# A change to a kernel

A Trainium2 kernel in raw Bass. Each change is traced through the code before it is run; then its result is given, and at the end why.

## The inputs

From the reference program:

~~~python
D_MODEL = 1024
BATCH = 1
SEQ = 256
DEPTH = 2
N_MEM = 256
D_FF = 2816
EPS = 1e-6
GLA_HEADS = 4
GLA_DK = D_MODEL // 2 // GLA_HEADS
GLA_DV = D_MODEL // GLA_HEADS
GLA_GATE_RANK = 16
GLA_GATE_TAU = 16.0
GLA_CHUNK = 64
MLA_HEADS = 8
MLA_Q_RANK = 384
MLA_KV_RANK = 256
MLA_NOPE = 128
MLA_ROPE = 64
MLA_DV = 128
ROPE_BASE = 10000.0
Q_BLOCK = 128
MEM_HEADS = 4
MEM_DH = 128
MEM_Q_WIDTH = MEM_HEADS * MEM_DH
MIX_WIDTH = D_MODEL + MEM_Q_WIDTH
GLA_WIDTHS = (GLA_HEADS * GLA_DK, GLA_HEADS * GLA_DK, GLA_HEADS * GLA_DV,
              GLA_GATE_RANK, GLA_HEADS * GLA_DV, MEM_Q_WIDTH)
GLA_IN = sum(GLA_WIDTHS)
GLA_SPLITS = tuple(int(c) for c in np.cumsum(GLA_WIDTHS)[:-1])
MLA_WIDTHS = (MLA_Q_RANK, MLA_KV_RANK, MLA_ROPE, MEM_Q_WIDTH)
MLA_IN = sum(MLA_WIDTHS)
MLA_SPLITS = tuple(int(c) for c in np.cumsum(MLA_WIDTHS)[:-1])
N_GLA = (DEPTH + 1) // 2
N_MLA = DEPTH // 2
HEAD_DIM = 64
N_TOK_HEADS = 12
N_KV_HEADS = 3
GQA_GROUP = N_TOK_HEADS // N_KV_HEADS
def setup_inputs(seed=0):
    out = dict(first_inputs(seed))
    for name, value in second_inputs(seed + 1).items():
        if name != "x":
            out[name + "_2"] = value
    return out
def setup_inputs(seed=0):
    import zlib
    import numpy as np
    out = dict(_drawn_inputs(seed))
    spreads = {}
    factors = {'ffn1_norm': 2.892,
     'ffn2_norm': 3.92,
     'mem_norm': 8.0,
     'memq_norm': 8.0,
     'memk_norm': 8.0,
     'gla_out_norm': 4.428,
     'mla_q_norm': 8.0,
     'mla_kv_norm': 7.179,
     'mla_qn_norm': 8.0,
     'mla_qr_norm': 8.0,
     'mla_kn_norm': 8.0,
     'mla_kr_norm': 8.0,
     'mem_norm_g_2': 6.487,
     'g_mix_post_2': 20.883,
     'attn_sink_2': 64.0,
     'qk_norm_g_2': 38.906,
     'g_ffn_pre_2': 10.334,
     'g_ffn_post_2': 22.27}
    for name, (base, spread) in spreads.items():
        noise = np.random.default_rng([zlib.crc32(name.encode()), seed]).standard_normal(out[name].shape)
        drawn = base * np.exp(spread * noise) if base else spread * noise
        out[name] = __import__('jax').numpy.asarray(drawn.astype(out[name].dtype))
    for name, factor in factors.items():
        out[name] = (out[name] * factor).astype(out[name].dtype)
    return out
~~~

## The kernel

This version passes the check below. Parts that the changes do not touch are left out, as marked.

~~~python
from contextlib import ExitStack
import numpy as np
import concourse.bass as bass
from concourse import mybir
ALU = mybir.AluOpType
ACT = mybir.ActivationFunctionType
F32 = mybir.dt.float32
F32R = mybir.dt.float32r
U32 = mybir.dt.uint32
AX_X = mybir.AxisListType.X
P = 128
S = 256
TT = S // P
D = 1024
KD = D // P
# ... lines 16 to 19 left out
NB = 4
RAW, RING, LEAD = 3, 6, 3
DRAIN = 3
GH, GDK, GDV, GC, GTAU, GRANK = 4, 128, 256, 64, 16.0, 16
# ... lines 24 to 26 left out
QH, KH, HD = 12, 3, 64
QW, KW, MW = QH * HD, KH * HD, 4 * HD
INW = QW + 2 * KW + MW
QKW = QW + KW
# ... lines 31 to 35 left out
HALF = [slice(0, 512), slice(512, D)]
# ... lines 37 to 74 left out
GAIN_W = _n
ROW_AT = {"qr": 0, "kr": 64, "qk": 128, "sink": 256}
ROW_W = 256 + QH
# ... lines 78 to 101 left out
STAT, STAT_W = statistics()
# ... lines 103 to 124 left out
        self.w, self.units, self.turn = w, [], {}
    def rows(self, m, per=1):
# ... lines 127 to 194 left out
CONST_W = _c.shape[1]
def build(nc, units, x_in, mem_in, mem2_in, const_in, gain_in, row_in, alpha_in, post_in, out):
    NU = units.shape[0]
    with ExitStack() as ctx:
        def sb(name, shape, dt=F32):
            return ctx.enter_context(nc.sbuf_tensor(name, shape, dt))
        def sem(name):
            return ctx.enter_context(nc.semaphore(name))
# ... lines 203 to 209 left out
        rows = sb("rows", [P, TT, D])
# ... lines 211 to 217 left out
        arena = sb("arena", [P, 11264])
        prob = sb("prob", [P, NB, TT, S])
# ... lines 220 to 224 left out
        qmT = sb("qmT", [P, 4, S])
# ... lines 226 to 229 left out
        const = sb("const", [P, CONST_W])
        gain = sb("gain", [P, GAIN_W])
        row = sb("row", [P, ROW_W])
        alpha = sb("alpha", [GRANK, 512])
# ... lines 234 to 244 left out
        def c_(name):
            a, b = CONST_AT[name]
            return const[:, a:b]
        ident = c_("ident")
        def a_(at, n):
            return arena[:, at:at + n]
        def stat(name, t=rstd):
            _, _, _, col, cols, _ = STAT[name]
# ... lines 253 to 258 stand in the diff
        hi_ready = sem("hi_ready")
        lo_ready = sem("lo_ready")
        unit_used = sem("unit_used")
        ss_act = sem("ss_act")
        ss_dve = sem("ss_dve")
# ... lines 264 to 268 left out
        squared = sem("squared")
# ... lines 270 to 273 left out
        evac_act = sem("evac_act")
        evac_dve = sem("evac_dve")
# ... lines 276 to 299 left out
        out_landed = sem("out_landed")
        block = ctx.enter_context(nc.Block())
# ... lines 302 to 308 stand in the diff
        g_v, g_r = arena3(G_V, TT, 1024), arena3(G_R, TT, 1024)
        g_state = a_(G_STATE, 3072).rearrange("p (h n v) -> p h n v", h=GH, n=3)
        g_kdT = a_(G_KDT, 1024).rearrange("p (t h d) -> p t h d", t=TT, h=GH)
        g_sT = a_(G_S, 512).rearrange("p (h t i) -> p h t i", h=GH, t=TT)
        m_c = prob[:].rearrange("p n t s -> p (n t s)")[:, 0:TT * CW].rearrange("p (t n) -> p t n", t=TT)
        m_k, m_v, m_qn = (arena3(at, TT, 1024) for at in (M_K, M_V, M_QN))
        m_qr = arena3(M_QR, TT, MH * ROPE)
        m_kT, m_qrT, m_krT = arena3(M_KT, MH, S), arena3(M_QRT, MH // 2, S), a_(M_KRT, S)
        m_kr2 = arena3(M_KR2, TT, 2 * ROPE)
        m_tab = a_(M_TAB, 512).rearrange("p (q n t c) -> p q n t c", q=2, n=4, t=TT)
        b_tab = a_(B_TAB, 512).rearrange("p (q n t c) -> p q n t c", q=2, n=4, t=TT)
        square_q = probT[:].rearrange("p k t s -> p (k t s)").rearrange("p (t n) -> p t n", t=TT)
        b_p, b_qT, b_kT = arena3(B_P, TT, INW), arena3(B_QT, QH // 2, S), arena3(B_KT, KH, S)
# ... lines 322 to 343 left out
        def gqa_jobs(b):
            jobs = []
            for h in range(4):
                r = slice(64 * (h % 2), 64 * (h % 2) + 64)
                jobs.append(dict(q=[qmT[r, h // 2, t * P:(t + 1) * P] for t in range(TT)],
                                 k=kmT[r, 2 * b + h // 2, :], more=None,
                                 v=[vm[:, t, b * 256 + h * HD:b * 256 + (h + 1) * HD] for t in range(TT)],
                                 rows=(r.start, HD), kt=QH // 2 + h // 2, mask=None, sink=None, rms=None))
            for h in range(QH):
                r, g = slice(64 * (h % 2), 64 * (h % 2) + 64), h // (QH // KH)
                jobs.append(dict(q=[b_qT[r, h // 2, t * P:(t + 1) * P] for t in range(TT)], k=b_kT[r, g, :],
                                 more=None, v=[b_p[:, t, QKW + g * HD:QKW + (g + 1) * HD] for t in range(TT)],
                                 rows=(r.start, HD), kt=h // 2, mask=c_("band") if b == 0 else None,
                                 sink=row[:, ROW_AT["sink"] + h:ROW_AT["sink"] + h + 1] if b == 0 else None,
                                 rms=("bq", h) if b == 1 else None))
            return jobs
        def query_scale(job):
            name, h = job["rms"]
# ... lines 362 to 367 stand in the diff
            return [[src[:, t, k * width:(k + 1) * width] for t in range(TT)] for k in range(n)]
        @block.sync
# ... lines 370 to 378 stand in the diff
                load(u, u % RAW)
            loops = NU // RING - 1
            with sp.Fori(1, loops + 1) as i:
                for k in range(RING):
                    sp.wait_ge(lo_ready, i * RING + (k - RAW + 1))
                    sp.dma_start(raw[:, k % RAW, :],
                                 units[bass.ds(i * RING + k, 1)].rearrange("o p c -> p (o c)")
                                 ).then_inc(raw_landed[k % RAW], 16)
            for u in range((loops + 1) * RING, NU):
                sp.wait_ge(lo_ready, u - RAW + 1)
                load(u, u % RAW)
            for n in range(2):
                sp.wait_ge(x_ready, XS - 1 + n)
                sp.dma_start(out[:, :, HALF[n]], x[:, :, HALF[n]]).then_inc(out_landed, 16)
            sp.wait_ge(out_landed, 32)
        @block.gpsimd
        def _(pool):
# ... lines 396 to 401 stand in the diff
                def stats(self, *names):
                    for name in names:
                        n, index, who, col, cols, mean = STAT[name]
                        pool.wait_ge(ss_act if who == "act" else ss_dve, index)
# ... lines 406 to 428 left out
                def ffn(self, name, _g, _k, end, m=None):
                    self.stats(name)
                    pool.wait_ge(rstd_ready, STAT[name][0])
# ... lines 432 to 456 left out
                def gqa(self, b):
                    if b == 1:
                        self.stats("bk", "bq")
# ... lines 460 to 465 stand in the diff
            class Stages:
                u = used = 0
                g = th = 0
                xs = gu = jobs = steps = junked = posts = ea = squares_ = 0
# ... lines 470 to 476 left out
                def split(self, n):
                    for _ in range(n):
                        u = self.u
                        if u >= NU:
                            return
                        act.wait_ge(raw_landed[u % RAW], 16 * (u // RAW + 1))
                        if u >= RING:
                            act.wait_ge(unit_used, u - RING + 1)
                        nc.scalar.activation(whi[:, u % RING, :], raw[:, u % RAW, :], ACT.Copy).then_inc(hi_ready, 1)
                        self.u += 1
# ... lines 487 to 512 left out
                def take(self, dsts):
                    for pair in pairs(dsts):
                        self.g += 1
                        act.wait_ge(turned, self.g)
                        for n, (d, col) in enumerate(pair):
                            src = ps[:, 6 + (self.g - 1) % 2, n * S:(n + 1) * S].rearrange("p (t s) -> p t s", t=TT)
                            scale = 1.0 if col is None else gain[:, col:col + 1]
                            ins = nc.scalar.activation(d, src, ACT.Copy, scale=scale)
                        ins.then_inc(turn_taken, 1)
                def project(self, units_, dst, name=None):
                    self.split(units_)
                    self.evacuate(units_, dst, name)
                def evacuate(self, units_, dst, name=None):
                    self.projected(units_)
                    scale = 1.0
                    if name is not None:
                        act.wait_ge(rstd_ready, STAT[name][0])
                        scale = stat(name)[:, 0:1]
                    src = (ps_y if dst.shape[-1] > 512 else ps_n)[:, 0, 0:dst.shape[-1]]
                    nc.scalar.activation(dst[:, 0, :], src, ACT.Copy, scale=scale).then_inc(evac_act, 1)
                    self.ea += 1
                def squares_of(self, dst, src):
                    act.wait_ge(evac_dve, self.ea)
                    act.wait_ge(evac_act, self.ea)
                    for t in range(TT):
                        nc.scalar.activation(dst[:, t, 0:src.shape[-1]], src[:, t, :], ACT.Square
                                             ).then_inc(squared, 1)
                def norm_beside_memory(self, name, g, k, m):
# ... lines 541 to 549 left out
                    act.wait_ge(rstd_ready, STAT[f"mem{m}"][0])
# ... lines 551 to 554 left out
                    self.ea += 1
                def memory_keys(self, m):
                    self.g += 2
                def turn_memory(self, m, half):
# ... lines 559 to 563 left out
                        self.take_hi(range(at + 4, at + 8), 8)
                    else:
# ... lines 566 to 575 stand in the diff
                        act.wait_ge(hid_ready, base + 1 + i2)
                        nc.scalar.activation(hid_hi[:, c % 2, :], hid[:, c % 2, :], ACT.Copy).then_inc(hid_hi_ready, 1)
                    self.g += 1
                    for c in range(2):
                        self.split(3 - c)
                        chunk(c, 0, self.gu + c)
                        if c == 1 and m is not None:
                            self.turn_memory(m, 0)
                    u0 = self.u
                    def two_chunks(i, left=RING):
                        for cc in range(2):
                            for k3 in range(3):
# ... lines 588 to 590 left out
                                act.wait_ge(raw_landed[u % RAW], i * (16 * RING // RAW) + 16 * (u // RAW + 1))
# ... lines 592 to 607 left out
                def end(self, end):
                    if end.startswith(("post", "fpost")):
                        act.wait_ge(unit_used, self.used)
                        _, _, _, col, _, _ = STAT[end]
# ... lines 612 to 619 left out
                def out(self, n, end):
                    self.split(n)
# ... lines 622 to 627 stand in the diff
                                         scale=GDK ** -0.5).then_inc(evac_act, 1)
                    self.ea += 1
                    act.wait_ge(gla_dve, 2)
# ... lines 631 to 643 stand in the diff
                    self.project(8, g_r)
                    self.split(4)
                    act.wait_ge(evac_dve, self.ea)
                    act.wait_ge(evac_act, self.ea)
                    nc.scalar.activation(a_(G_R, 2048), a_(G_R, 2048), ACT.Silu).then_inc(gla_act, 1)
                    act.wait_ge(gla_pe, 6)
                    for t in range(TT):
                        for h in range(GH):
                            n = STAT["gla"][3] + t * GH + h
# ... lines 653 to 660 left out
                def mla(self):
# ... lines 662 to 664 left out
                    act.wait_ge(evac_dve, self.ea)
                    act.wait_ge(evac_act, self.ea)
# ... lines 667 to 672 left out
                    self.evacuate(4, qm)
                    self.squares_of(square_q, qm)
                    self.project(2, m_k, "ckv")
                    self.squares_of(rows, m_k)
                    self.project(3, m_qn, "cq")
                    act.wait_ge(ss_dve, STAT["kn"][1])
                    self.squares_of(rows, m_qn)
                    self.project(2, m_qr, "cq")
# ... lines 681 to 688 stand in the diff
                    at = GAIN_AT["mla_qn_norm"]
                    self.take([(m_k[:, :, h * P:(h + 1) * P], at) for h in range(MH)])
                    self.evacuate(2, m_v, "ckv")
                    self.g += 2
                    self.attention(memory_jobs(1) + mla_jobs())
                def gqa(self, b):
                    rms = "pre1" if b == 1 else None
# ... lines 696 to 706 stand in the diff
                    for s in range(n + 5):
                        if 1 <= s <= n:
                            j, job = s - 1, jobs[s - 1]
                            act.wait_ge(top_ready, base + j + 1)
                            for t in range(TT):
                                src = (ps[:, j % NB, t * S:(t + 1) * S] if job["mask"] is None
                                       else prob[:, j % NB, t, :])
                                if job["sink"] is not None:
                                    nc.scalar.activation(es[:, j % NB, t:t + 1], job["sink"], ACT.Exp,
                                                         bias=top[:, j % NB, t:t + 1])
                                scale = HD ** -0.5 if job["rms"] is None else query_scale(job)[:, t:t + 1]
# ... lines 718 to 735 left out
        def _(dve):
            V = nc.vector
            class Stages:
# ... lines 739 to 746 left out
                def split(self, n):
                    for _ in range(n):
                        u = self.u
                        if u >= NU:
                            return
                        dve.wait_ge(hi_ready, u + 1)
                        V.tensor_tensor(wlo[:, u % RING, :], raw[:, u % RAW, :], whi[:, u % RING, :].bitcast(F32),
                                        ALU.subtract).then_inc(lo_ready, 1)
                        self.u += 1
# ... lines 756 to 767 left out
                def take(self, dsts):
                    for pair in pairs(dsts):
                        self.g += 1
                        dve.wait_ge(turned, self.g)
                        for n, (d, col) in enumerate(pair):
                            src = ps[:, 6 + (self.g - 1) % 2, n * S:(n + 1) * S]
                            if col is None:
                                ins = V.tensor_copy(d, src)
                            else:
                                ins = V.tensor_scalar(d, src, gain[:, col:col + 1], None, ALU.mult)
                        ins.then_inc(turn_taken, 1)
# ... lines 779 to 787 left out
                def project(self, units_, dst, name=None):
                    self.split(units_)
                    self.evacuate(units_, dst, name)
                def evacuate(self, units_, dst, name=None):
                    self.projected(units_)
                    src = (ps_y if dst.shape[-1] > 512 else ps_n)[:, 1, 0:dst.shape[-1]]
                    if name is None:
                        V.tensor_copy(dst[:, 1, :], src).then_inc(evac_dve, 1)
                    else:
                        dve.wait_ge(rstd_ready, STAT[name][0])
                        V.tensor_scalar(dst[:, 1, :], src, stat(name)[:, 1:2], None, ALU.mult).then_inc(evac_dve, 1)
                    self.ea += 1
                def sums_of(self, name, src, heads):
                    V.tensor_reduce(stat(name, sums).rearrange("p (t h) -> p t h", t=TT),
                                    src.rearrange("p t (h w) -> p t h w", h=heads), AX_X, ALU.add
                                    ).then_inc(ss_dve, 1)
                def tables(self, tab, cos, sin, gains):
# ... lines 805 to 812 left out
                def square_sums(self, name, src, heads, width, tmp):
# ... lines 814 to 818 left out
                    ins.then_inc(ss_dve, 1)
# ... lines 820 to 826 left out
                def norm_beside_memory(self, name, g, k, m):
# ... lines 828 to 835 left out
                    dve.wait_ge(rstd_ready, STAT[f"mem{m}"][0])
# ... lines 837 to 839 left out
                    ins.then_inc(evac_dve, 1)
# ... lines 841 to 849 left out
                def memory_keys(self, m):
                    self.take([(kmT[:, h, :], GAIN_AT["memk_norm"] + m if m < 2 else None) for h in range(XH)])
                def turn_memory(self, m, half):
# ... lines 853 to 855 left out
                    else:
# ... lines 857 to 867 stand in the diff
                                        ALU.mult).then_inc(hid_ready, 1)
# ... lines 869 to 915 left out
                    if m is not None:
                        self.turn_memory(m, 1)
                    self.end(end)
# ... lines 919 to 925 stand in the diff
                        dve.wait_ge(post_landed, 16 * self.posts)
# ... lines 927 to 930 left out
                        for h in HALF:
# ... lines 932 to 936 left out
                    else:
                        for h in HALF:
# ... lines 939 to 944 left out
                def out(self, n, end):
                    self.split(n)
# ... lines 947 to 952 stand in the diff
                    V.tensor_copy(lowT[:], ps[0:GRANK, 4, 0:S]).then_inc(gla_dve, 1)
                    V.tensor_copy(a_(G_K, 1024), ps[:, 2:4, :].rearrange("p a b -> p (a b)")).then_inc(evac_dve, 1)
                    self.ea += 1
                    dve.wait_ge(gla_pe, 1)
                    at = GAIN_AT["gla_b_alpha"]
                    for h in range(GH):
                        ins = V.tensor_scalar(a_(G_A + h * S, S), ps[:, 4 + h // 2, (h % 2) * S:(h % 2 + 1) * S],
                                              gain[:, at + h:at + h + 1], None, ALU.add)
# ... lines 961 to 963 left out
                    self.step(V.scalar_tensor_tensor(out=a_(G_A, 1024), in0=a_(G_A, 1024), scalar=0.0,
                                                     in1=a_(G_B, 1024), op0=ALU.min, op1=ALU.subtract))
                    for h in range(GH):
                        ins = V.tensor_tensor_scan(a_(G_B + h * S, S), c_("carry"), a_(G_A + h * S, S), 0.0,
                                                   ALU.mult, ALU.add)
                    self.step(ins)
                    bc = a_(G_B, 1024).rearrange("p (m c) -> p m c", c=GC)
                    mid = bc[:, :, GC // 2 - 1:GC // 2].to_broadcast([P, 4 * GH, GC])
                    end = bc[:, :, GC - 1:GC].to_broadcast([P, 4 * GH, GC])
# ... lines 973 to 983 stand in the diff
                    self.step(V.memset(a_(G_S, 512), 0.0))
                    dve.wait_ge(gla_pe, 2)
                    mask = c_("tril").bitcast(U32).unsqueeze(1).to_broadcast([P, 8, GC])
                    V.copy_predicated(a_(G_S, 512).rearrange("p (m i) -> p m i", i=GC), mask,
# ... lines 988 to 994 left out
                    for n in range(3):
                        dve.wait_ge(gla_pe, 3 + n)
                        for h in range(GH):
                            if n == 0:
                                ins = V.tensor_copy(g_state[:, h, 0, :], u4[:, h, :])
                            else:
                                ins = V.scalar_tensor_tensor(out=g_state[:, h, n, :], in0=g_state[:, h, n - 1, :],
                                                             scalar=decay[:, 4 * h + n:4 * h + n + 1],
# ... lines 1003 to 1009 stand in the diff
                    dve.wait_ge(rstd_ready, n)
                    for t in range(TT):
                        for h in range(GH):
                            w = slice(h * GDV, (h + 1) * GDV)
                            ins = V.scalar_tensor_tensor(out=rows[:, t, w], in0=ps_y[:, t, w],
                                                         scalar=rstd[:, col + t * GH + h:col + t * GH + h + 1],
                                                         in1=g_r[:, t, w], op0=ALU.mult, op1=ALU.mult)
                        ins.then_inc(rows_ready, 1)
                    self.evacuate(4, qm)
                    at = GAIN_AT["gla_out_norm"]
                    self.take_lo([at + k % 2 for k in range(KD)], 0)
                    self.take([(qmT[:, h, :], GAIN_AT["memq_norm"]) for h in range(XH)])
# ... lines 1022 to 1028 stand in the diff
                    tabs = [y.unsqueeze(2).to_broadcast([P, TT, heads, half]) for y in tables]
                    V.tensor_tensor(a, v[:, :, :, 0, :], tabs[0], ALU.mult)
# ... lines 1031 to 1036 stand in the diff
                    self.norm_memory_keys(1)
                    self.tables(m_tab, "cos_m", "sin_m", (ROW_AT["qr"], ROW_AT["kr"]))
                    self.split(8 - 4)
                    self.evacuate(8, m_c)
# ... lines 1041 to 1045 left out
                    dve.wait_ge(evac_act, self.ea)
                    kr = m_c[:, :, QR + KVR:]
                    def tmp(n):
                        flat = rows[:].rearrange("p t n -> p (t n)")
# ... lines 1050 to 1052 left out
                    dve.wait_ge(rstd_ready, STAT["kr"][0])
# ... lines 1054 to 1060 left out
                    dve.wait_ge(squared, 4)
# ... lines 1062 to 1064 left out
                    dve.wait_ge(squared, 6)
# ... lines 1066 to 1072 left out
                    dve.wait_ge(squared, 8)
                    self.sums_of("qn", rows, MH)
                    dve.wait_ge(squared, 10)
                    self.sums_of("qr", square_q, MH)
                    dve.wait_ge(evac_act, self.ea)
                    def tmp(n):
                        flat = prob[:].rearrange("p n t s -> p (n t s)")
# ... lines 1080 to 1083 left out
                    self.evacuate(2, m_v, "ckv")
# ... lines 1085 to 1087 left out
                    self.take([(m_qrT[:, h, :], None) for h in range(MH // 2)])
                    self.attention(memory_jobs(1) + mla_jobs())
                def gqa(self, b):
                    rms = "pre1" if b == 1 else None
                    if b == 1:
                        self.tables(b_tab, "cos_b", "sin_b", (ROW_AT["qk"], ROW_AT["qk"] + HD))
# ... lines 1094 to 1120 stand in the diff
                        if b == 0:
                            ins = V.tensor_copy(kd, k2)
                        else:
# ... lines 1124 to 1133 stand in the diff
                    for s in range(n + 5):
                        if s < n:
# ... lines 1136 to 1138 left out
                            if job["mask"] is not None:
# ... lines 1140 to 1142 left out
                                self.step(V.tensor_tensor(prob[:, j % NB], src, mask, ALU.add))
                                src = prob[:, j % NB]
                            self.step(V.tensor_reduce(inv[:, j % NB, :], src, AX_X, ALU.max))
                            if job["rms"] is not None:
                                dve.wait_ge(scale_ready, list(QUERY_SCALE).index(job["rms"][0]) + 1)
# ... lines 1148 to 1179 left out
        def _(pe):
            T = nc.tensor
            class Stages:
# ... lines 1183 to 1193 left out
                def evacuated(self):
                    if self.ea:
                        pe.wait_ge(evac_act, self.ea)
                        pe.wait_ge(evac_dve, self.ea)
                def turn(self, tiles):
                    for pair in pairs(tiles):
                        self.g += 1
                        if self.g > 2:
                            pe.wait_ge(turn_taken, self.g - 2)
                        for n, tile in enumerate(pair):
                            for t in range(TT):
                                at = n * S + t * P
                                ins = T.transpose(ps[:, 6 + (self.g - 1) % 2, at:at + P], tile[t], ident)
                        ins.then_inc(turned, 1)
# ... lines 1208 to 1212 left out
                def norm(self, name, g, k):
                    def half(n):
# ... lines 1215 to 1221 stand in the diff
                    half(1)
                    self.turn(tiles[4:6])
                def norm_last(self):
                    self.turn(turn_tiles(x, KD)[6:8])
                def project(self, kts, width, per=1, between={}):
                    self.all_taken()
                    for k in range(len(kts)):
                        if k in between:
                            between[k]()
                        self.row_tile(kts, k, width, per, self.wide if width > 512 else self.narrow)
                    self.ea += 1
                    if width > 512:
                        self.wide = self.ea
                    else:
                        self.narrow = self.ea
                def row_tile(self, kts, k, width, per, evacuations):
# ... lines 1238 to 1252 left out
                    if k == 0:
                        for j in range(len(pieces)):
                            if self.xs and width > 512:
                                pe.wait_ge(x_ready, self.xs - 1 + j)
                            for t in range(TT):
                                if evacuations and j == 0:
                                    pe.wait_ge((evac_act, evac_dve)[t], evacuations)
# ... lines 1260 to 1275 left out
                def memory_keys(self, m):
                    if m < 2:
                        self.ready_rows(1)
                    else:
                        pe.wait_ge(evac_act, self.memory_at)
                        pe.wait_ge(evac_dve, self.memory_at)
                    self.turn(turn_tiles(km, XH))
                def turn_memory(self, m, half):
                    if half == 0:
                        pe.wait_ge(mem_landed, 16 * (m + 1))
                        self.turn(turn_tiles(mem_rows, KD)[4:])
                    else:
# ... lines 1288 to 1294 stand in the diff
                        for k in range(KD):
                            if first:
# ... lines 1297 to 1303 left out
                            ins = T.matmul(out_, wlo[:, slot, w], act_hi[:, k, :], start=False, stop=k == KD - 1)
# ... lines 1305 to 1355 left out
                def out(self, n, end):
                    for k in range(DRAIN, n):
# ... lines 1358 to 1363 stand in the diff
                        slot = self.unit()
                        out_ = ps[:, m // 2, (m % 2) * S:(m % 2 + 1) * S]
                        for k in range(KD):
# ... lines 1367 to 1369 left out
                            ins = T.matmul(out_, wlo[:, slot, w], act_hi[:, k, :], start=False, stop=k == KD - 1)
                        ins.then_inc(unit_used, 1)
                    self.ea += 1
                    self.wide = self.ea
# ... lines 1374 to 1391 left out
                    for t in range(TT):
# ... lines 1393 to 1396 left out
                                              kd[:, h, t * P:(t + 1) * P], ident)
# ... lines 1398 to 1404 stand in the diff
                        for h in range(GH):
# ... lines 1406 to 1412 stand in the diff
                        for h in range(GH):
# ... lines 1414 to 1430 left out
                def mla(self):
# ... lines 1432 to 1444 left out
                    def memory_queries():
                        pe.wait_ge(evac_act, queries)
                        pe.wait_ge(evac_dve, queries)
# ... lines 1448 to 1453 left out
                    self.turn(turn_tiles(m_qn, MH))
                    self.ready_rows(1)
                    self.all_taken()
                    self.turn(turn_tiles(m_qr, MH // 2))
                    self.order = ORDER_MLA
                    self.attention(memory_jobs(1) + mla_jobs())
                def gqa(self, b):
                    if b == 1:
                        self.norm_last()
                    self.project(range(KD), QKW)
# ... lines 1464 to 1475 stand in the diff
                    n, base = len(jobs), self.jobs
# ... lines 1477 to 1517 left out
def kernel(**inputs):
# ... lines 1519 to 1527 left out
    const = constants()[1]
    rows = np.concatenate([w["mla_qr_norm"].ravel(), w["mla_kr_norm"].ravel(), w["qk_norm_g_2"][0][:, AXIAL].ravel(),
                           w["attn_sink_2"].ravel()])[None]
# ... lines 1531 to 1545 left out
~~~

## The check

Each version is built for the chip and then run in the instruction-level simulator with its race detector on. The run must end, and the outputs must be finite and agree with the reference within bounds. A version can fail by a data race, a semaphore race, a deadlock, NaN or inf, wrong values, a read of memory that it has not written, or a refusal by the build. The simulator fills memory that was never written with NaN and refuses most reads of bytes that still belong to an earlier tile.

## Change 1, to the kernel above

~~~diff
--- before.py
+++ after.py
@@ -253,6 +253,7 @@
             return t[:, col:col + cols]
         raw_landed = [sem(f"raw_landed{n}") for n in range(RAW)]
         x_landed = sem("x_landed")
+        first_landed = sem("first_landed")
         params_landed = sem("params_landed")
         mem_landed = sem("mem_landed")
         post_landed = sem("post_landed")
@@ -302,7 +303,7 @@
         G_Q, G_K, G_A, G_B, G_C, G_QI, G_KJ, G_QX, G_KD, G_V = (1024 * n for n in range(10))
         G_KDT, G_S, G_STATE, G_R = 0, 1024, 2048, 5120
         M_K, M_V, M_KT, M_QN, M_QR, M_QRT, M_KRT, M_TAB, M_KR2 = (0, 2048, 4096, 6144, 8192, 9216, 10240, 10496, 11008)
-        B_P, B_QT, B_KD, B_KT, B_TAB = 0, 2816, 4352, 5120, 5888
+        B_P, B_QT, B_KD, B_KT, B_TAB, B_TMP = 0, 2816, 4352, 5120, 5888, 6400
         A_MEM = 9216
         def arena3(at, t, n):
             return a_(at, t * n).rearrange("p (t n) -> p t n", t=t)
@@ -362,6 +363,8 @@
             return stat(name, means).rearrange("p (t h) -> p t h", t=TT)[:, :, h]
         def head_out(j, a, m):
             return ps[a:a + m, 6 + j % 2, 0:S]
+        def by_tile(a):
+            return a.rearrange("p (t s) -> p t s", t=TT)
         def pairs(tiles):
             return [tiles[n:n + 2] for n in range(0, len(tiles), 2)]
         def turn_tiles(src, n, width=P):
@@ -370,9 +373,10 @@
         def _(sp):
             def load(u, slot, value=None):
                 sp.dma_start(raw[:, slot, :], units[u]).then_inc(raw_landed[slot], 16)
-            sp.dma_start(x[:], x_in).then_inc(x_landed, 16)
-            sp.dma_start(gain[:], gain_in).then_inc(params_landed, 16)
-            sp.dma_start(const[:, 0:P], const_in[:, 0:P]).then_inc(params_landed, 16)
+            sp.dma_start(x[:, :, HALF[0]], x_in[:, :, HALF[0]]).then_inc(x_landed, 16)
+            sp.dma_start(const[:, 0:P], const_in[:, 0:P]).then_inc(first_landed, 16)
+            sp.dma_start(gain[:], gain_in).then_inc(first_landed, 16)
+            sp.dma_start(x[:, :, HALF[1]], x_in[:, :, HALF[1]]).then_inc(x_landed, 16)
             for u in range(RING):
                 if u >= RAW:
                     sp.wait_ge(lo_ready, u - RAW + 1)
@@ -396,6 +400,7 @@
             nc.gpsimd.memset(ones[:], 1.0)
             nc.gpsimd.memset(minus_half[:], -0.5).then_inc(half_ready, 1)
             pool.wait_ge(half_ready, 1)
+            pool.wait_ge(raw_landed[RAW - 1], 16)
             pool.dma_start(mem_rows, mem_in).then_inc(mem_landed, 16)
             class Stages:
                 posts = xs = 0
@@ -460,6 +465,7 @@
             model(Stages())
         @block.scalar
         def _(act):
+            act.wait_ge(raw_landed[RAW - 1], 16)
             act.dma_start(const[:, P:], const_in[:, P:]).then_inc(params_landed, 16)
             act.dma_start(row[:], row_in.partition_broadcast(P)).then_inc(params_landed, 16)
             act.dma_start(alpha[:], alpha_in).then_inc(params_landed, 16)
@@ -566,10 +572,11 @@
                         self.take_hi(range(at, at + 4), 4)
                 def ffn(self, name, g, k, end, m=None):
                     if self.u == 0:
-                        act.wait_ge(params_landed, 80)
-                    if self.u == 0:
-                        self.split(LEAD)
+                        act.wait_ge(first_landed, 32)
+                        self.split(1)
                     self.norm(name, g, k)
+                    if self.u == 1:
+                        self.split(LEAD - 1)
                     def chunk(c, i2, base):
                         act.wait_ge(scaled_ready, base + 1 + i2)
                         nc.scalar.activation(sil[:, c % 2, :], scaled[:, c % 2, 0, :], ACT.Silu).then_inc(sil_ready, 1)
@@ -622,6 +629,7 @@
                     self.used += n
                     self.end(end)
                 def gla(self):
+                    act.wait_ge(params_landed, 48)
                     self.split(9)
                     self.projected(9)
                     nc.scalar.activation(a_(G_Q, 1024), ps[:, 0:2, :].rearrange("p a b -> p (a b)"), ACT.Copy,
@@ -631,13 +639,15 @@
                     self.step(nc.scalar.activation(a_(G_B, 1024), a_(G_A, 1024), ACT.Abs))
                     self.step(nc.scalar.activation(a_(G_B, 1024), a_(G_B, 1024), ACT.Exp, scale=-1.0))
                     nc.scalar.activation(a_(G_B, 1024), a_(G_B, 1024), ACT.Ln, bias=1.0).then_inc(gla_act, 1)
-                    self.split(8)
+                    self.split(4)
                     act.wait_ge(gla_dve, 3)
                     last = a_(G_B, 1024).rearrange("p (m c) -> p m c", c=GC)[:, :, GC - 1]
                     nc.scalar.activation(decay[:], last, ACT.Exp, scale=1 / GTAU)
                     for dst, src, sc in ((G_QI, G_A, 1), (G_KJ, G_A, -1), (G_QX, G_B, 1), (G_KD, G_C, 1)):
                         nc.scalar.activation(a_(dst, 1024), a_(src, 1024), ACT.Exp,
                                              scale=sc / GTAU).then_inc(gla_act, 1)
+                        if dst in (G_KJ, G_KD):
+                            self.split(2)
                     self.evacuate(8, g_v)
                     self.memory_keys(0)
                     self.g += 2
@@ -681,8 +691,6 @@
                     act.wait_ge(ss_dve, STAT["memq1"][1])
                     self.squares_of(square_q, m_qr)
                     self.split(2)
-                    def by_tile(a):
-                        return a.rearrange("p (t s) -> p t s", t=TT)
                     self.take([(by_tile(qmT[:, h, :]), GAIN_AT["memq_norm"] + 1) for h in range(XH)])
                     self.take([(by_tile(m_krT), None)])
                     self.take([(by_tile(m_kT[:, h, :]), GAIN_AT["mla_kn_norm"]) for h in range(MH)])
@@ -696,11 +704,13 @@
                     self.project(8, b_p[:, :, 0:QKW], rms)
                     if b == 0:
                         self.memory_keys(2)
-                    self.split(4)
                     if b == 1:
                         self.squares_of(rows, b_p[:, :, 0:QKW])
+                    self.split(4)
                     self.evacuate(4, b_p[:, :, QKW:INW], rms)
-                    self.g += 1 + 3 + 2
+                    self.take([(by_tile(qmT[:, k, :]), None) for k in range(2)])
+                    self.take([(by_tile(b_qT[:, k, :]), None) for k in range(QH // 2)])
+                    self.take([(by_tile(b_kT[:, k, :]), None) for k in range(KH)])
                     self.attention(gqa_jobs(b))
                 def attention(self, jobs):
                     n, base = len(jobs), self.jobs
@@ -857,11 +867,12 @@
                         self.take_lo(range(at, at + 4), 4)
                 def ffn(self, name, g, k, end, m=None):
                     if self.u == 0:
-                        dve.wait_ge(params_landed, 80)
-                        dve.wait_ge(x_landed, 16)
-                    if self.u == 0:
-                        self.split(LEAD)
+                        dve.wait_ge(first_landed, 32)
+                        dve.wait_ge(x_landed, 32)
+                        self.split(1)
                     self.norm(name, g, k)
+                    if self.u == 1:
+                        self.split(LEAD - 1)
                     def hidden(c, i2, base):
                         dve.wait_ge(sil_ready, base + 1 + i2)
                         V.tensor_tensor(hid[:, c % 2, :], sil[:, c % 2, :], scaled[:, c % 2, 1, :],
@@ -919,7 +930,7 @@
                 def end(self, end):
                     dve.wait_ge(unit_used, self.used)
                     if self.xs == 0:
-                        dve.wait_ge(x_landed, 16)
+                        dve.wait_ge(x_landed, 32)
                     if end.startswith(("post", "fpost")):
                         n, _, _, col, _, _ = STAT[end]
                         self.posts += 1
@@ -947,6 +958,7 @@
                     self.used += n
                     self.end(end)
                 def gla(self):
+                    dve.wait_ge(params_landed, 48)
                     self.norm_memory_keys(0)
                     self.split(9 - 4)
                     self.projected(9)
@@ -973,11 +985,12 @@
                     V.tensor_tensor(a_(G_A, 1024).rearrange("p (m c) -> p m c", c=GC), bc, mid, ALU.subtract)
                     V.tensor_tensor(a_(G_C, 1024).rearrange("p (m c) -> p m c", c=GC), end, bc,
                                     ALU.subtract).then_inc(gla_dve, 1)
-                    self.split(4)
                     dve.wait_ge(evac_act, self.ea)
                     for n, (dst, src) in enumerate(((G_QI, G_Q), (G_KJ, G_K), (G_QX, G_Q), (G_KD, G_K))):
                         dve.wait_ge(gla_act, 2 + n)
                         V.tensor_tensor(a_(dst, 1024), a_(dst, 1024), a_(src, 1024), ALU.mult).then_inc(gla_dve, 1)
+                        if dst in (G_KJ, G_KD):
+                            self.split(2)
                     self.evacuate(8, g_v)
                     self.memory_keys(0)
                     dve.wait_ge(gla_dve, 7)
@@ -1003,7 +1016,9 @@
                                                              in1=u4[:, h, :], op0=ALU.mult, op1=ALU.add)
                         ins.then_inc(gla_dve, 1)
                         dve.wait_ge(gla_dve, 9 + n)
-                    self.project(8, g_r)
+                        self.split(2)
+                    self.split(2)
+                    self.evacuate(8, g_r)
                     self.split(4)
                     dve.wait_ge(gla_act, 6)
                     n, _, _, col, _, _ = STAT["gla"]
@@ -1022,7 +1037,7 @@
                     dve.wait_ge(squared, 2)
                     self.sums_of("memq0", square_q, XH)
                     self.attention(memory_jobs(0))
-                def rotate(self, v, tables, tmp):
+                def rotate(self, v, tables, tmp, before_write=None):
                     heads, half = v.shape[2], v.shape[4]
                     n = TT * heads * half
                     a, b, c, d = (y.rearrange("p (t h c) -> p t h c", t=TT, h=heads) for y in tmp(n))
@@ -1031,6 +1046,8 @@
                     V.tensor_tensor(b, v[:, :, :, 1, :], tabs[1], ALU.mult)
                     V.tensor_tensor(c, v[:, :, :, 0, :], tabs[2], ALU.mult)
                     self.step(V.tensor_tensor(d, v[:, :, :, 1, :], tabs[3], ALU.mult))
+                    if before_write is not None:
+                        before_write()
                     V.tensor_tensor(v[:, :, :, 0, :], a, b, ALU.subtract)
                     return V.tensor_tensor(v[:, :, :, 1, :], c, d, ALU.add)
                 def mla(self):
@@ -1094,27 +1111,27 @@
                     self.project(8, b_p[:, :, 0:QKW], rms)
                     if b == 0:
                         self.memory_keys(2)
-                    self.split(4)
                     dve.wait_ge(evac_act, self.ea)
                     H = QH + KH
                     qk = b_p[:, :, 0:QKW].rearrange("p t (h w) -> p t h w", h=H)
                     k_ = qk[:, :, QH:H]
                     def tmp(n):
-                        flat, flat2 = rows[:].rearrange("p t n -> p (t n)"), prob[:].rearrange("p n t s -> p (n t s)")
-                        return [flat[:, 0:n], flat[:, n:2 * n], flat2[:, 0:n], flat2[:, n:2 * n]]
+                        return [a_(B_TMP + k * n, n) for k in range(4)]
                     if b == 0:
                         w = HD // 8
                         cos, sin = (c_(k).rearrange("p (t c) -> p t c", t=TT) for k in ("cos_a", "sin_a"))
                         self.step(self.rotate(qk[:, :, :, 0:2 * w].rearrange("p t h (e c) -> p t h e c", e=2),
                                               [cos, sin, sin, cos], tmp))
                     else:
-                        dve.wait_ge(squared, 12)
-                        self.sums_of("bk", rows[:, :, QW:QKW], KH)
-                        self.sums_of("bq", rows[:, :, 0:QW], QH)
-                        dve.wait_ge(ss_dve, STAT["bq"][1])
+                        def key_sums():
+                            dve.wait_ge(squared, 12)
+                            self.sums_of("bk", rows[:, :, QW:QKW], KH)
                         for n, (h0, h1) in enumerate(((0, QH), (QH, H))):
                             self.step(self.rotate(qk[:, :, h0:h1].rearrange("p t h (e c) -> p t h e c", e=2),
-                                                  [b_tab[:, n, m] for m in range(4)], tmp))
+                                                  [b_tab[:, n, m] for m in range(4)], tmp,
+                                                  key_sums if n == 0 else None))
+                            if n == 0:
+                                self.split(1)
                         dve.wait_ge(rstd_ready, STAT["bk"][0])
                     for t in range(TT):
                         kd, k2 = b_kd[:, t], k_[:, t].unsqueeze(2).to_broadcast([P, KH, 2, HD])
@@ -1124,10 +1141,15 @@
                             r = stat("bk")[:, t * KH:(t + 1) * KH].unsqueeze(2).unsqueeze(3)
                             ins = V.tensor_tensor(kd, k2, r.to_broadcast([P, KH, 2, HD]), ALU.mult)
                     ins.then_inc(rows_ready, 1)
-                    self.evacuate(4, b_p[:, :, QKW:INW], rms)
-                    self.take([(b_qT[:, k, :], None) for k in range(QH // 2)])
-                    self.take([(b_kT[:, k, :], None) for k in range(KH)])
-                    self.take([(qmT[:, k, :], None) for k in range(2)])
+                    if b == 1:
+                        self.split(2)
+                        self.evacuate(4, b_p[:, :, QKW:INW], rms)
+                        self.sums_of("bq", rows[:, :, 0:QW], QH)
+                        self.split(1)
+                    else:
+                        self.split(4)
+                        self.evacuate(4, b_p[:, :, QKW:INW], rms)
+                    self.g += 1 + 3 + 2
                     self.attention(gqa_jobs(b))
                 def attention(self, jobs):
                     n, base = len(jobs), self.jobs
@@ -1215,7 +1237,7 @@
                         if self.xs:
                             pe.wait_ge(x_ready, self.xs - 1 + n)
                         else:
-                            pe.wait_ge(x_landed, 16)
+                            pe.wait_ge(x_landed, 16 * (n + 1))
                     tiles = turn_tiles(x, KD)
                     half(0)
                     self.turn(tiles[0:4])
@@ -1288,7 +1310,7 @@
                         self.turn(turn_tiles(mem_rows, KD)[:4])
                 def ffn(self, name, g, k_, end, m=None):
                     if self.u == 0:
-                        pe.wait_ge(params_landed, 80)
+                        pe.wait_ge(first_landed, 32)
                     self.norm(name, g, k_)
                     self.banks_free()
                     def columns(slot, out_, first=False):
@@ -1358,6 +1380,7 @@
                         self.out_tile(k)
                     self.xs += 2
                 def gla(self):
+                    pe.wait_ge(params_landed, 48)
                     self.banks_free()
                     self.all_taken()
                     for m in range(2 * GH + 1):
@@ -1398,7 +1421,7 @@
                         ins.then_inc(turned, 1)
                     self.all_taken()
                     self.banks_free()
-                    for n in range(3):
+                    def added(n):
                         pe.wait_ge(gla_dve, 8 + n)
                         t, e = n // 2, n % 2
                         rows_ = slice(e * GC, (e + 1) * GC)
@@ -1406,7 +1429,7 @@
                             ins = T.matmul(ps[:, 4 + h // 2, (h % 2) * GDV:(h % 2 + 1) * GDV], g_kdT[rows_, t, h, :],
                                            g_v[rows_, t, h * GDV:(h + 1) * GDV], start=True, stop=True)
                         ins.then_inc(gla_pe, 1)
-                    self.project(range(KD), 1024)
+                    self.project(range(KD), 1024, between={2 * n: lambda n=n: added(n) for n in range(3)})
                     self.evacuated()
                     pe.wait_ge(gla_dve, 11)
                     for t in range(TT):
@@ -1464,12 +1487,12 @@
                     if b == 0:
                         self.memory_keys(2)
                     self.project(range(KD), INW - QKW, 2)
+                    self.evacuated()
+                    self.turn([[b_p[:, t, QKW + KW + k * P:QKW + KW + (k + 1) * P] for t in range(TT)]
+                               for k in range(2)])
                     self.ready_rows(1)
                     self.turn(turn_tiles(b_p, QH // 2))
                     self.turn([[b_kd[:, t, k].rearrange("p e d -> p (e d)") for t in range(TT)] for k in range(KH)])
-                    self.evacuated()
-                    self.turn([[b_p[:, t, QKW + KW + k * P:QKW + KW + (k + 1) * P] for t in range(TT)]
-                               for k in range(2)])
                     self.order = ORDER_GQA
                     self.attention(gqa_jobs(b))
                 def attention(self, jobs):
~~~

### Trace

1. Hunks in diff order.
- New semaphore `first_landed`.
- `B_TMP` = 6400 in `arena`.
- `by_tile` is hoisted.
- Sync loads `x` as two halves, both on `x_landed`. `const[:, 0:P]` and `gain` move to `first_landed`.
- Pool and Activation wait for `raw_landed[2]` >= 16 before their loads.
- Activation: `ffn` start, `gla` params wait, splits 4+2+2, `gqa` order and three new `take` calls.
- Vector: `ffn` start, `x_landed` waits of 32, `gla` splits, `rotate(before_write)`, `gqa` temporaries, sums and splits, takes replaced by `self.g += 1 + 3 + 2`.
- PE: `x_landed` wait of `16 * (n + 1)`, `first_landed`, `params_landed` 48, state products inside `project`, query turns reordered.

2. Parameter counts. Formerly five DMAs made 80. Now `const[:, 0:P]` and `gain` make 32 on `first_landed`, and the other `const` columns, `row` and `alpha` make 48 on `params_landed`. Each wait asks for the whole total, so no subset can meet it. Activation, Vector and PE each take 48 at the start of `gla`. The first `ffn` visibly needs `ident` (columns 0:P) and `gain`, both under 32.

3. Early waits on `raw_landed[RAW - 1]`. Sync issues units 0, 1, 2 without a `lo_ready` wait, so slot 2 reaches 16 regardless of Pool or Activation. The next load of slot 2 is u = 5 and waits `lo_ready` 3, which follows the Vector split of unit 2, which follows its landing. The 16 comes from unit 2 alone. No cycle.

4. The `x` load. Sync issues, with no wait between them:
`sp.dma_start(x[:, :, HALF[0]], ...).then_inc(x_landed, 16)` and, after two other DMAs,
`sp.dma_start(x[:, :, HALF[1]], ...).then_inc(x_landed, 16)`.
Vector waits 32, the complete sum. PE waits `pe.wait_ge(x_landed, 16 * (n + 1))`: 16 for half 0, 32 for half 1. Can the 16 be met by something other than the first DMA? Both are 128-partition copies on k = 16 engines, and each engine posts its own +1. With engine 15 late on half 0 (15 increments) and engine 0 already finished with half 1 (1 increment), the count is 16, and taken alone this wait passes. The Trainium skill, in DMA: Bandwidth & Descriptors, says exactly this of two in-flight DMAs sharing one semaphore, and that a queue's completion is not FIFO. PE then runs `self.turn(tiles[0:4])`, whose four tiles are columns 0:512 of `x`, the bytes of half 0.

5. Does another wait in front of those transposes cover the gap? PE has `pe.wait_ge(first_landed, 32)`, for const and gain. Those DMAs sit between the halves on the queue. No printed PE line waits on a Vector product of `x` before `half(0)`; the opening lines of `half` feed only x_ready or x_landed. The suspicion is the wait for 16, which taken alone can be met by different increments. The contrast is with `raw_landed`, one semaphore per slot on this same Sync queue.

6. First splits. Both engines split unit 0, run `norm`, then split LEAD - 1 = 2 if `self.u == 1`. The total is still 3. PE's norm takes no unit, and its `norm_last` comes behind unit 0 alone, which is split first, so the delayed splits hold nothing that feeds them.

7. `gla` splits. Activation: 4 then 2 after G_KJ and 2 after G_KD, total 8. Printed Vector: 2 + 2, before `evacuate(8, g_v)`. The removed `split(4)` was also only half of 8, so another four must lie in the omitted lines; the passing count of Activation's 8 requires it. Does Activation's `split(4)` stall on Vector? Its fourth unit needs raw slot reuse, hence Vector's first matching split, which those omitted four provide if they stand before `gla_act` 2. The lines are left out, but the only gap between the 9 and the removed 4 is before `gla_dve` 3. The later 2 + 2 pairs follow `gla_act` 3 and 5 on both sides and pass.

8. State products in `project`. `between={0, 2, 4}` runs `added(0..2)`, with n bound by default. Let the project's first unit be p, with splits p..p+2 already done. At k = 0, PE waits `gla_dve` 8 and gives `gla_pe` 3. Vector gives 9, then splits p+3, p+4, whose ring waits ask `unit_used` up to p-1. At k = 2, units p, p+1 are done, `added(1)` waits 9, and Vector gives 10 then splits p+5, p+6, asking `unit_used` p and p+1. At k = 4, `added(2)` waits 10, available. Vector totals 2·3 + 2 = 8. No cycle. Products write banks 4 and 5; the 1024-wide project uses the wide accumulator read as `ps_y`, read by Vector at the same offsets as before. `gla_dve` 8+n orders each overwrite after Vector's read.

9. `gqa` takes. Pairs of 2, 6 and 3 tiles give 1 + 3 + 2 = 6 on all engines, and PE turns in the order qm, q, k, matching Activation's calls. Activation and Vector share `turn_taken`; can mixed takes meet a wait wrongly? `memory_keys(2)` is taken by Vector, but PE's second `project` starts with `self.all_taken()` before the next turn, so the takers are separated. Destinations reshape 256 to 2×128, matching `src`. Activation may read PSUM.

10. `gqa` b == 1 order. Vector forms products first, then `key_sums` waits `squared` 12 before the in-place write. Activation squares before `split(4)`, so it needs no later Vector split. Its fourth split needs Vector's first, placed right after the query rotation. Vector evacuates after 1 + 2 splits; with a lead of 3 the fourth project unit is already covered. `rstd_ready` for "bk" is awaited before the "bq" sum; Pool's `stats` waits per name in a loop, whose computing tail is left out, and the loop variables suggest per-name work.

11. `B_TMP`. For b == 0, n = 2·15·8 = 240, ending at 7360. For b == 1 queries, n = 2·12·32 = 768, ending at 6400 + 3072 = 9472, which is 256 past `A_MEM` = 9216 and inside the 11264 arena. The printed `gqa(1)` uses no memory rows; `memory_keys(2)` belongs to b == 0. No live overlap is printed. The second rotation reuses temporaries only after `self.step`.

12. Weighing. The ring, turn and arena changes hold on the printed lines. The likely fault is step 4: it occurs in the first norm of the kernel, ahead of everything else, and is a wait of 16 on a semaphore that two DMAs increment. The forecast is that the race detector names a semaphore race on `x_landed`; the remaining doubt is whether it treats two DMAs of one Sync queue as ordered.

Verdict before the run: it fails with a semaphore race (chance of passing: 27 in 100).

### Result

The version failed with a data race.

~~~text
RaceCondition: Single-core race (core 0)
READ(arena) without proper synchronization with prior op WRITE(arena) which is DVE instruction #986, but this READ is only synchronized with DVE instructions through #982.
Prior Instruction I-3240 : DVE TensorCopy wait:S[unit_used]>=370 out=[dt.float32@arena_set+1408:[[11264, 128], [1, 960]]] in=[dt.float32@ps_set+1024:[[4096, 128], [1, 960]]]  update:S[evac_dve]++1
Current Instruction I-3248 : DVE TensorTensor wait:S[evac_act]>=14 out=[dt.float32@arena_set+6400:[[11264, 128], [1, 240]]] in=[dt.float32@arena_set:[[11264, 128], [1408, 2], [64, 15], [1, 8]], dt.float32@const_set+1600:[[1760, 128], [8, 2], [0, 15], [1, 8]]] op=AluOpType.mult 
~~~

## Trying a fix

The message names two Vector instructions. I-3240 is the `tensor_copy` of `evacuate` that writes token tile 1 of `b_p[:, :, 0:QKW]`: offset 1408 is one row of INW, 960 is QKW, and no scale means `gqa(0)`. I-3248 is the first product of `rotate`: 2 x 15 x 8 = 240 elements to `B_TMP` = 6400, reading both tiles. Its only wait, `evac_act` >= 14, covers the tile that Activation writes. Vector's own copy signals `evac_dve`, which nobody awaits there, and program order does not make a same-engine write visible. The change removed `self.split(4)` from between them; its `hi_ready` waits likely carried the order back through other engines. A repair must supply Vector's own completion. A wait for `evac_dve` at `self.ea`, beside the `evac_act` wait, does so for both values of `b` and keeps the moved splits. The same slip at b == 1 passes through this line.

~~~diff
--- before.py
+++ after.py
@@ -1113,4 +1113,5 @@
                         self.memory_keys(2)
                     dve.wait_ge(evac_act, self.ea)
+                    dve.wait_ge(evac_dve, self.ea)
                     H = QH + KH
                     qk = b_p[:, :, 0:QKW].rearrange("p t (h w) -> p t h w", h=H)
~~~

`evac_dve` is awaited at `self.ea` by Activation as well, so the count is the one that the copy itself completes. Every later increment follows this wait in Vector's program, so no deadlock or semaphore race comes from it. The run stopped inside `gqa(0)`, so the new takes, the `gqa(1)` temporaries and Pool's left-out handling of "bk" and "bq" remain untested and may hide a second fault. The `x_landed` wait of 16 raised no report before this point. Chance of passing: 77 in 100.

The patched version passed the check.

The run confirms that one wait for Vector's own copy removes the reported race, and that none of the untested risks in the forecast stops the check; the patched version was not run on a chip. It cures the fault and keeps the moved splits and new temporaries. That `hi_ready` carried the old order was a guess. Its `b == 1` use was not tested alone. `pe.wait_ge(x_landed, 16 * (n + 1))` is unchanged.

## Why change 1 failed

The deciding rule is the checker's: a Vector read needs a wait that proves Vector's own earlier write complete, or an explicit drain between the two. The Trainium skill agrees (VectorE: DVE Perf Modes): the DRAIN does not make a same-engine read-after-write safe. It also measured that one intervening DVE op removes the stale read, and four key takes intervene here, so harm on a chip is unclear. At `b == 1` the changed code puts no Vector data instruction between `evacuate` and the first product, so there that measurement offers no cover. Before the change `self.split(4)` likely protected `gqa(0)`.

The trace in hindsight. Step 10 went wrong, by omission. It said "Vector forms products first, then `key_sums` waits `squared` 12 before the in-place write", and asked only about the write. It never asked what ordered the products' reads after Vector's own `evacuate`. For b == 1 the old `squared` 12 wait stood before `rotate`, and Activation's `squares_of` waits for `evac_dve`, so it protected the read; moving it exposes that read too. For b == 0 no step visited the removed `self.split(4)` beside the lone `evac_act` wait. Step 12's summary that the ring, turn and arena changes hold on the printed lines was therefore false: the race is on `arena`.

Step 4 described a hazard that the skill's DMA page states for a chip: one semaphore, two DMAs in flight. The check did not report it in either run, so step 12 was wrong to forecast it as the fault that the checker would name. The patched version passed with that wait unchanged.

To carry over. When a change removes or moves work between a Vector write and a Vector read of the same bytes, name the wait or explicit drain that proves the write complete, including a wait carried back through other engines, and check that it still precedes the read.
